# A change to a kernel

A Trainium2 kernel in raw Bass. Each change is traced through the code before it is run; then its result is given, and at the end why.

## The inputs

From the reference program:

~~~python
D_MODEL = 1024
BATCH = 1
SEQ = 1024
DEPTH = 1
CTX_LEN = 256
GRID_W = 64
HEAD_DIM = 64
HY_WIDTH = D_MODEL // 4
GQA_HEADS = (D_MODEL // 2) // HEAD_DIM
GQA_KV_HEADS = 2
NA_HEADS = (D_MODEL // 4) // HEAD_DIM
NA_KH = 8
NA_KW = 16
Q_BLOCK = 128
ROPE_THETA = 10000.0
HY_EMB_DIM = 33
HY_FILTER_WIDTH = 64
HY_SHORT = 3
HY_DECAY_TARGET = 1e-2
HY_FAST_DECAY = 0.3
HY_SLOW_DECAY = 1.5
FFN_HIDDEN = int(math.ceil(8 * D_MODEL / 3 / 256)) * 256
NORM_EPS = 1e-6
ATTN_SCALE = HEAD_DIM ** -0.5
HY_COLS = 3 * HY_WIDTH
GQA_Q_COLS = GQA_HEADS * HEAD_DIM
GQA_KV_COLS = GQA_KV_HEADS * HEAD_DIM
NA_COLS = NA_HEADS * HEAD_DIM
IN_COLS = HY_COLS + GQA_Q_COLS + 2 * GQA_KV_COLS + 3 * NA_COLS
MIX_WIDTH = HY_WIDTH + GQA_Q_COLS + NA_COLS
SPLIT_POINTS = [int(v) for v in np.cumsum([HY_COLS, GQA_Q_COLS, GQA_KV_COLS, GQA_KV_COLS, NA_COLS, NA_COLS])]
kernel_name = 'hybrid_hyena_gqa_natten_dit'
_drawn_inputs = setup_inputs
def setup_inputs(seed: int = 0) -> dict:
    key = jax.random.key(seed)
    ks = iter(jax.random.split(key, 32))
    def nrm(shape, s):
        return jax.random.normal(next(ks), shape, jnp.float32) * s
    D = D_MODEL
    L = DEPTH
    F = HY_FILTER_WIDTH
    return {
        'x': nrm((BATCH, SEQ, D), 1.0),
        'c': nrm((BATCH, D), 1.0),
        'ctx': nrm((BATCH, CTX_LEN, D), 1.0),
        'c_ctx': nrm((D,), 1.0),
        'w_mod': nrm((L, D, 6 * D), 0.5 * D ** -0.5),
        'b_mod': nrm((L, 6 * D), 0.02),
        'g_mix': 1.0 + nrm((L, D), 0.05),
        'g_ffn': 1.0 + nrm((L, D), 0.05),
        'w_in': nrm((L, D, IN_COLS), D ** -0.5),
        'w_out': nrm((L, MIX_WIDTH, D), MIX_WIDTH ** -0.5),
        'hy_conv_w': nrm((L, HY_SHORT, HY_COLS), 0.5),
        'hy_conv_b': nrm((L, HY_COLS), 0.02),
        'hy_f_w1': nrm((L, HY_EMB_DIM, F), HY_EMB_DIM ** -0.5),
        'hy_f_b1': nrm((L, F), 0.1),
        'hy_f_w2': nrm((L, F, F), F ** -0.5),
        'hy_f_b2': nrm((L, F), 0.1),
        'hy_f_w3': nrm((L, F, F), F ** -0.5),
        'hy_f_b3': nrm((L, F), 0.1),
        'hy_f_wout': nrm((L, F, 2 * HY_WIDTH), 0.05 * F ** -0.5),
        'hy_f_freq': 1.0 + nrm((L, F), 0.05),
        'hy_skip': nrm((L, HY_WIDTH), 0.5),
        'qk_g_q': 1.0 + nrm((L, HEAD_DIM), 0.05),
        'qk_g_k': 1.0 + nrm((L, HEAD_DIM), 0.05),
        'na_rpb': nrm((L, NA_HEADS, 2 * NA_KH - 1, 2 * NA_KW - 1), 0.1),
        'w_ffn_in': nrm((L, D, 2 * FFN_HIDDEN), D ** -0.5),
        'w_ffn_out': nrm((L, FFN_HIDDEN, D), FFN_HIDDEN ** -0.5),
        'g_final': 1.0 + nrm((D,), 0.05),
    }
def setup_inputs(seed=0):
    import zlib
    import numpy as np
    out = dict(_drawn_inputs(seed))
    spreads = {}
    factors = {'ctx': 3.983,
     'b_mod': 2.923,
     'g_mix': 8.0,
     'g_ffn': 28.336,
     'hy_conv_b': 8.0,
     'hy_f_b1': 8.0,
     'hy_f_b2': 6.84,
     'hy_f_b3': 4.65,
     'hy_f_freq': 8.0,
     'qk_g_q': 32.461,
     'qk_g_k': 31.427,
     'na_rpb': 200.0}
    for name, (base, spread) in spreads.items():
        noise = np.random.default_rng([zlib.crc32(name.encode()), seed]).standard_normal(out[name].shape)
        drawn = base * np.exp(spread * noise) if base else spread * noise
        out[name] = __import__('jax').numpy.asarray(drawn.astype(out[name].dtype))
    for name, factor in factors.items():
        out[name] = (out[name] * factor).astype(out[name].dtype)
    return out
~~~

## The kernel

This version passes the check below. Parts that the changes do not touch are left out, as marked.

~~~python
import math
from contextlib import ExitStack
import numpy as np
import concourse.bass as bass
import concourse.mybir as mybir
F32 = mybir.dt.float32
F16 = mybir.dt.float16
ACT = mybir.ActivationFunctionType
ALU = mybir.AluOpType
AX = mybir.AxisListType.X
P = 128
S, C, D = 1024, 256, 1024
NT, NC, KD = S // P, C // P, D // P
# ... lines 14 to 16 left out
GRID_W, ROWS, KH, KW = 64, 16, 8, 16
FH = 2816
KF = FH // P
# ... lines 20 to 24 left out
WS = 2.0 ** 8
HS = 2.0 ** -6
PSC = 2.0 ** 12
VS = 2.0 ** 4
GS = 2.0 ** -8
# ... lines 30 to 34 left out
V_BMOD, V_GMIX, V_GFFN, V_C, V_CC, V_CW, V_CB, V_SKIP = 0, 48, 56, 64, 72, 80, 98, 104
N_ROWS = 106
CHUNKS = (["mod"] * 8 + ["ff", "ff", "hy", "ff", "ff", "hy"] + ["late"] * 3 + ["hy"] + ["late"] * 9
          + ["fwd", "fwd", "late", "inv", "fwd", "late", "inv", "fwd", "late", "inv", "late", "inv"]
          + ["qkv"] * 6 + ["wo"] * 4 + ["fi"] * KF + ["fo"] * KF)
N_EARLY = CHUNKS.index("wo")
AS_IS = ("ff", "mod", "late", "fwd", "inv")
# ... lines 42 to 44 left out
def chunk_arrivals(c):
    return sum(1 + (CHUNKS[i] == "fi") for i in range(c + 1) if chunk_slot(i) == chunk_slot(c))
def chunk_before(c):
    return next((i for i in range(c - 1, -1, -1) if chunk_slot(i) == chunk_slot(c)), None)
# ... lines 49 to 55 stand in the diff
    names = "abcd"[:len(v.shape) - 1]
    return v if len(names) == 1 else v.rearrange(f"p {' '.join(names)} -> p ({' '.join(names)})")
def constants():
    pos = np.arange(S)
# ... lines 60 to 65 left out
    perm = np.concatenate([np.arange(0, S, 2), np.arange(1, S, 2)])
# ... lines 67 to 87 left out
    first = np.clip(w_ - KW // 2, 0, GRID_W - KW)[:, None]
# ... lines 89 to 106 left out
    def __init__(self, v, it=0):
        self.v, self.it, self.par, self.na = v, it, v % 2, v < HN * NT
# ... lines 109 to 122 left out
class Chain:
    def __init__(self, eng, sem):
        self.eng, self.sem, self.n = eng, sem, 0
    def step(self, ins):
        ins.then_inc(self.sem, 1)
        self.n = self.n + 1
    def wait(self):
        self.eng.wait_ge(self.sem, self.n)
    def enter(self, it, per):
        self.base = self.n
        self.per = per
        self.n = it * per + self.base
    def leave(self, count):
        self.n = self.base + count * self.per
def build(nc, io, cst, out):
    ctx = ExitStack()
    with ctx:
        sem = lambda name: ctx.enter_context(nc.semaphore(name))
        arena = ctx.enter_context(nc.sbuf_tensor("arena", [P, 207 * 256], F32))
# ... lines 142 to 147 stand in the diff
            v = arena[:, o:o + n]
            names = "abcd"[:len(shape)]
            if len(shape) > 1:
                v = v.rearrange(f"p ({' '.join(names)}) -> p {' '.join(names)}",
                                **{c: s for c, s in zip(names, shape)})
            return v
        def f16(kb, *shape):
            n = int(np.prod(shape))
            o = int(kb * 256)
            v = arena[:, o:o + n // 2].bitcast(F16)
            names = "abcd"[:len(shape)]
            if len(shape) > 1:
                v = v.rearrange(f"p ({' '.join(names)}) -> p {' '.join(names)}",
                                **{c: s for c, s in zip(names, shape)})
            return v
# ... lines 163 to 165 left out
        mod = f32(1.25, 48, 2)
        am = f32(1.625, 8, 2)
        af = f32(1.6875, 8, 2)
# ... lines 169 to 186 left out
        PSf = PS[:, :, :].rearrange("p a b -> p (a b)")
        RAW = lambda s: 4 + 8 * s
        Z = 108
# ... lines 190 to 193 left out
        hT = f16(68, 2, KD, S)
# ... lines 195 to 241 left out
        J = f32(20, 2, 18, GRID_W)
        bias = f32(36, 2, 5, 10, GRID_W)
        mixtok = f32(68, NT, 768)
        PT = f16(92, 2, 2, 10, P)
        oab = f32(36, NT, HQ, 2, HD)
        woS = [f16(Z + 59 + 8 * i, 2, 4, 512) for i in range(4)]
        mixT = f16(Z + 8, 2, 6, S)
        gate1 = f32(Z + 95, D)
        gate2 = f32(Z + 91, D)
# ... lines 251 to 262 stand in the diff
        small_in = sem("filter_network_in")
        rest_in = sem("rest_in")
        x_in = [sem(f"x_in{i}") for i in range(3)]
        raw_in = [sem(f"raw_in{i}") for i in range(4)]
        split_hi = sem("split_hi")
        split_lo = sem("split_lo")
# ... lines 269 to 293 left out
        hT_f = sem("h_modulated")
        hT_rdy = sem("h_split")
# ... lines 296 to 340 left out
        wo_mm = sem("output_projection")
        x1_rdy = sem("x1_ready")
        x1_sum = sem("x1_summed")
        x1_in = sem("x_again_in")
        sq1 = sem("x1_squares")
# ... lines 346 to 352 stand in the diff
        fi_lo = sem("gated_lo")
        fo_used = sem("ffn_out_chunk_used")
        fo_x = sem("x2_summed")
# ... lines 356 to 373 left out
        w_fo = io["w_ffn_out"][0].rearrange("(k p) n -> p k n", p=P)
        first = [
# ... lines 376 to 414 left out
        def arrived(eng, c, more=0):
            eng.wait_ge(raw_in[chunk_slot(c)], more * 16 + 16 * chunk_arrivals(c))
        def stacks(g, t, par):
# ... lines 418 to 425 left out
                n_q, o, s = (HQ, 0, 0) if g == 0 else (HN, 512, 128)
                v = stk[par][:, o:o + n_q * 128].rearrange("p (h a d) -> p h a d", h=n_q, a=2)
                out.append((v[:, :, 0], v[:, :, 1], nT[par][:, s:s + n_q * HD].rearrange("p (h d) -> p h d", d=HD)))
# ... lines 429 to 434 stand in the diff
                before = chunk_before(c)
                if before is not None:
                    kind = CHUNKS[before]
                    if kind in ("ff", "fwd"):
                        sp.wait_ge(spec_mm, n_of_kind(before, "ff", "fwd"))
                    elif kind == "inv":
                        sp.wait_ge(inv_mm, n_of_kind(before, "inv"))
                    elif kind == "mod":
                        sp.wait_ge(mod_used, n_of_kind(before, "mod"))
                    elif kind == "late":
                        sp.wait_ge(late_used, 2 * n_of_kind(before, "late"))
                    elif kind == "wo":
                        sp.wait_ge(wo_split, n_of_kind(before, "wo"))
                    else:
                        sp.wait_ge(split_lo, n_split(before))
                sp.dma_start(raw(c, *shape), src).then_inc(raw_in[chunk_slot(c)], 16)
            for dst, src in first:
                sp.dma_start(dst, src).then_inc(first_in, 16)
            n_of = dict.fromkeys(CHUNKS, 0)
            for c in range(N_EARLY):
# ... lines 455 to 464 left out
                kind = CHUNKS[c]
# ... lines 466 to 491 left out
            for h in range(HN):
                if h >= 2:
                    sp.wait_ge(bias_rdy, 5 * (h - 1))
                for a in range(2):
                    src = bass.AP(tensor=skew, offset=(h * 19 + 1 - a) * 64 * P + 63,
                                  ap=[[P - 1, 64], [64 * P, 18], [1, GRID_W]])
                    sp.dma_start(J[64 * a:64 * a + 64, h % 2], src).then_inc(J_in[h % 2], 16)
                if h == 1:
                    sp.wait_ge(pr_tc, NU)
                    for n in range(2):
                        sp.dma_start((gate1, gate2)[n], gates[n].partition_broadcast(P)).then_inc(gates_in, 16)
                    for n in range(2):
                        load(chunk_index("wo", n), w_out[:, 0:4, 512 * n:512 * n + 512], (4, 512))
            for n in range(2, 4):
                load(chunk_index("wo", n), w_out[:, 4:8, 512 * (n % 2):512 * (n % 2) + 512], (4, 512))
            sp.wait_ge(bias_add, NNA)
            for i in range(4):
                if i >= 2:
                    sp.wait_ge(oab_sum, 2 * i - 2)
                sp.dma_start(x1[:, 2 * i:2 * i + 2], x_rows[:, 2 * i:2 * i + 2]).then_inc(x1_in, 16)
            c0 = chunk_index("fi", 0)
            def load_fi(j, b):
                for g in range(2):
                    sp.dma_start(f32(RAW(b), KD, 2, P)[:, :, g], w_fi[:, :, bass.ds(j * P + g * FH, P)])\
                        .then_inc(raw_in[b], 16)
# ... lines 517 to 535 stand in the diff
            sp.wait_ge(out_done, 16 * NT)
        @block.gpsimd
        def _(pool):
# ... lines 539 to 541 left out
            own.wait()
            for i, (a, b) in enumerate(((0, 4), (4, 8), (8, 10))):
# ... lines 544 to 554 left out
            for h in range(HN):
# ... lines 556 to 563 left out
                for kind in range(5):
                    o = bias_shift(kind)
                    last = pool.tensor_tensor(bias[:, h % 2, kind], J[:, h % 2, o:o + 10],
                                              rmask[:, kind, :].unsqueeze(2).broadcast_to((P, 10, GRID_W)), ALU.add)
                    last.then_inc(bias_rdy, 1)
            for n in range(4):
# ... lines 570 to 574 left out
                if hy:
                    own.step(pool.tensor_scalar(r[:, 0:2], r[:, 0:2], WS / HS, None, ALU.mult))
                own.step(pool.tensor_scalar(r[:, hy:4], r[:, hy:4], WS, None, ALU.mult))
                own.wait()
                own.step(pool.tensor_copy(woS[n][:, 0], r))
                own.wait()
                pool.tensor_tensor(woS[n][:, 1], r, woS[n][:, 0], ALU.subtract).then_inc(wo_split, 1)
            for t in range(NT):
# ... lines 583 to 591 stand in the diff
        @block.tensor
        def _(pe):
            def mm(out, lhsT, rhs, start, stop):
                return pe.matmul(out, lhsT, rhs, start=start, stop=stop, skip_group_check=True)
# ... lines 596 to 604 left out
            def taps(nt):
# ... lines 606 to 608 left out
                mm(PS[:, 6 + nt % 2, :], fh[o:o + FW, t * P:t * P + P], fwo[o:o + FW], True, True).then_inc(taps_mm, 1)
# ... lines 610 to 743 left out
            def project(u, par, g, t, is_ctx, it=None):
# ... lines 745 to 750 left out
                pair = 0 if g == 0 else 2
# ... lines 752 to 818 left out
            def weigh(u):
# ... lines 820 to 822 left out
                for i, kt in enumerate(tiles):
# ... lines 824 to 827 left out
                    first, last = i == 0, i == len(tiles) - 1
# ... lines 829 to 889 left out
            with pe.Fori(0, 2) as it:
                for b in range(2):
                    pe.wait_ge(x1_rdy, it * 2 + b + 1)
                    project_out(it * 2 + 2 + b, b)
            def turn_x1(n):
                if n % KD == 0:
                    pe.wait_ge(xn1_rdy, (1, len(X1_PARTS))[n // KD])
                if n >= 4:
                    pe.wait_ge(hT_f, 20 + n - 3)
                turn_x(xn1, range(4), 4 + n % 4, n % KD)
            pe.wait_ge(x1_rdy, 5)
# ... lines 901 to 945 stand in the diff
                                for half in range(2):
                                    ins = mm(PS[:, 2 * t + half, :], prodT[:, part, k0 + kk, tok(4 * grp + t)],
                                             foS[s][:, o, kk, half * 512:half * 512 + 512],
                                             start and kk == 0 and part + o == 0, stop and kk == 1 and part == 1)
                    if stop:
# ... lines 951 to 957 stand in the diff
                pe.wait_ge(split_lo, n0)
                down(0, grp % 2, grp, True, False)
                with pe.Fori(0, 4) as it:
# ... lines 961 to 967 stand in the diff
        @block.scalar
        def _(act):
            for dst, src in small:
                act.dma_start(dst, src).then_inc(small_in, 16)
            def hi_of(c, dst):
                arrived(act, c)
                n = int(np.prod(dst.shape[2:]))
                src = f32(RAW(chunk_slot(c)), n)
                act.activation(flat(dst[:, 0]), src, ACT.Copy, scale=WS).then_inc(split_hi, 1)
            act.wait_ge(cols_rdy, 1)
            act.activation(silu_c.rearrange("p k n -> p n k"),
                           cols[:, V_C:V_C + 16].rearrange("p (n k) -> p n k", n=2), ACT.Silu).then_inc(silu_rdy, 1)
# ... lines 980 to 982 left out
            for t in range(10):
                if t == 8:
                    act.wait_ge(mod_used, 4)
                    act.copy(mrow[0:2, 0], PSf[0:2, 0:GW]).then_inc(mrow_rdy, 1)
                act.wait_ge(x_in[t // 4], 16)
                act.activation(f32(68 + 4 * t, D), xs[:, t], ACT.Square, accum_out=ss[:, t:t + 1]).then_inc(sq_done, 1)
# ... lines 989 to 997 left out
            for n in range(20):
# ... lines 999 to 1001 left out
                if n < 16:
                    f = n % KD
                    act.activation(htmp[:, n % 2], PS[:, n % 4], ACT.Identity, scale=am[:, f, 0:1],
                                   bias=mod[:, f, 0:1]).then_inc(hT_f, 1)
# ... lines 1006 to 1018 left out
            for ct in range(6):
# ... lines 1020 to 1023 left out
                act.activation(dst, PSf[:, 1024 * (ct % 2):1024 * (ct % 2) + 1024], ACT.Identity,
                               scale=cwb[:, 6 + ct:7 + ct], bias=cols[:, V_CB + ct:V_CB + ct + 1]).then_inc(hy_mid, 1)
# ... lines 1026 to 1041 left out
            def from_psum(u, it=0):
# ... lines 1043 to 1051 left out
                elif g == 1:
# ... lines 1053 to 1055 left out
                    act.activation(V[:, tt, 0:2, 0], ps[:, 128:256].rearrange("p (h d) -> p h d", h=2), ACT.Copy,
                                   scale=VS / WS).then_inc(pr_v, 1)
                else:
                    act.activation(nT[par][:, 0:256], ps[:, 0:256], ACT.Copy, scale=1 / WS)
                    act.activation(V[:, tt, 2:6, 0], ps[:, 256:512].rearrange("p (h d) -> p h d", h=4), ACT.Copy,
                                   scale=VS / WS).then_inc(pr_v, 1)
# ... lines 1062 to 1118 left out
            def exponentials(u):
# ... lines 1120 to 1127 left out
                act.activation(flat(Pb[:, u.par, 0:w]), PSf[:, 1536 * u.par:1536 * u.par + w * P], ACT.Exp,
                               bias=nmax[:, u.par:u.par + 1], accum_out=esum[:, u.v % 4:u.v % 4 + 1]).then_inc(s_exp, 1)
# ... lines 1130 to 1161 left out
            with act.Fori(0, NT - 1) as it:
# ... lines 1163 to 1166 left out
            scaled(Unit(NV - 1))
            for t in range(NT):
                act.wait_ge(mx_mm, t + 1)
# ... lines 1170 to 1178 stand in the diff
                    act.wait_ge(sq1, t)
# ... lines 1180 to 1223 stand in the diff
                act.wait_ge(fo_gated, it + base_c - c1 + 1)
                act.activation(flat(foS[s][:, 0]), f32(RAW(s), 2048), ACT.Copy, scale=WS).then_inc(split_hi, 1)
            def x2_square(t):
# ... lines 1227 to 1229 left out
                act.activation(osq, x1[:, t], ACT.Square, accum_out=ss[:, t:t + 1]).then_inc(fo_sq, 1)
            with act.Fori(0, 4) as it:
                for b in range(2):
                    act.wait_ge(fo_used, it * 2 + b + 1)
                    fo_hi(b, c1 + 2 + b, it * 2)
# ... lines 1235 to 1250 left out
        def _(dve):
            own = Chain(dve, dve_own)
            def lo_of(c, dst):
                n = int(np.prod(dst.shape[2:]))
                dve.wait_ge(split_hi, n_split(c))
                dve.scalar_tensor_tensor(flat(dst[:, 1]), f32(RAW(chunk_slot(c)), n), WS, flat(dst[:, 0]),
                                         ALU.mult, ALU.subtract).then_inc(split_lo, 1)
# ... lines 1258 to 1319 left out
            def split_h(n, f, hi, lo):
                dve.wait_ge(hT_f, n + 1)
                own.step(dve.tensor_copy(hi, f))
                own.wait()
                dve.tensor_tensor(lo, f, hi, ALU.subtract).then_inc(hT_rdy, 1)
# ... lines 1325 to 1544 left out
            def residual(t):
                dve.wait_ge(wo_mm, t + 1)
                dve.scalar_tensor_tensor(wtmp[:, t % 2], PSf[:, 1024 * (t % 2):1024 * (t % 2) + 1024], 1 / WS, gate1,
                                         ALU.mult, ALU.mult).then_inc(x1_rdy, 1)
                dve.wait_ge(x1_rdy, t + 1)
                dve.tensor_tensor(x1[:, t], x1[:, t], wtmp[:, t % 2], ALU.add).then_inc(x1_sum, 1)
            def mean1(n):
                a, b = X1_PARTS[n]
                dve.wait_ge(sq1, b)
                dve.tensor_scalar(ss[:, a:b], ss[:, a:b], 1.0 / D, EPS, ALU.mult, ALU.add).then_inc(ms1, 1)
            def normalise1(n):
                dve.wait_ge(rs1, n + 1)
                if n:
                    dve.wait_ge(hT_mm, 20 + KD)
                for t in range(*X1_PARTS[n]):
# ... lines 1560 to 1567 stand in the diff
                dve.scalar_tensor_tensor(mixT[:, 1, :, cut], PSf[:, o:o + 768].rearrange("p (f t) -> p f t", f=6),
                                         1 / (PSC * VS), mixT[:, 0, :, cut], ALU.mult, ALU.subtract).then_inc(mx_lo, 1)
            for t in range(4):
# ... lines 1571 to 1573 left out
            for t in range(NT):
                residual(t)
                if t == 0:
# ... lines 1577 to 1583 stand in the diff
                    normalise1(0)
                    for n in range(4):
                        split_h1(n)
                if t == 6:
                    mean1(1)
                    for n in range(4, 8):
                        split_h1(n)
# ... lines 1591 to 1619 stand in the diff
                w = f32(RAW(s), 2, D)
# ... lines 1621 to 1629 stand in the diff
                dve.scalar_tensor_tensor(flat(foS[s][:, 1]), f32(RAW(s), 2048), WS, flat(foS[s][:, 0]),
                                         ALU.mult, ALU.subtract).then_inc(split_lo, 1)
            def gate_out(t):
                dve.wait_ge(fo_mm, t + 1)
                dve.tensor_tensor(x1[:, t], x1[:, t], PSf[:, 1024 * (t % 4):1024 * (t % 4) + 1024], ALU.add)\
                    .then_inc(fo_x, 1)
            def mean_out(t):
                dve.wait_ge(fo_sq, t + 1)
                dve.tensor_scalar(ss[:, t:t + 1], ss[:, t:t + 1], 1.0 / D, EPS, ALU.mult, ALU.add).then_inc(fo_ms, 1)
            def norm_out(t):
                dve.wait_ge(fo_rs, t + 1)
                dve.scalar_tensor_tensor(x1[:, t], x1[:, t], rs[:, t:t + 1], gfin, ALU.mult, ALU.mult).then_inc(fo_y, 1)
            with dve.Fori(0, 4) as it:
                for b in range(2):
# ... lines 1644 to 1649 stand in the diff
            gate_out(2)
            gate_out(3)
            dve.wait_ge(gf_in, 16)
# ... lines 1653 to 1657 left out
            with dve.Fori(0, 4) as it:
# ... lines 1659 to 1684 left out
~~~

## The check

Each version is built for the chip and then run in the instruction-level simulator with its race detector on. The run must end, and the outputs must be finite and agree with the reference within bounds. A version can fail by a data race, a semaphore race, a deadlock, NaN or inf, wrong values, a read of memory that it has not written, or a refusal by the build. The simulator fills memory that was never written with NaN and refuses most reads of bytes that still belong to an earlier tile. The race detector takes semaphore waits and drains, with what follows from them, as order. Queue order serves between TensorE's matmuls and transposes, except in the row-tile case below; on another engine it does not order a compute instruction's write after an earlier compute instruction's read, whatever the distance. It also counts as data races, when nothing orders them, two engines on one PSUM bank and 32-partition quadrant, reads included; two matmuls from different row tiles of one tiling mode into one bank and quadrant; and two Pool instructions in which different Q7 cores both read or both write the same 16 partitions, the cores being counted from each operand's start partition. A wait on an engine's compute instruction covers its earlier compute instructions. Most reads of SBUF or PSUM bytes last written under another tensor's name are refused, padding included.

## Change 1, to the kernel above

~~~diff
--- before.py
+++ after.py
@@ -49,7 +49,14 @@
 def n_of_kind(c, *kinds):
     return sum(k in kinds for k in CHUNKS[:c + 1])
 def n_split(c):
-    return sum(k not in AS_IS and k != "wo" for k in CHUNKS[:c + 1])
+    return sum(k not in AS_IS and k not in ("wo", "fi") for k in CHUNKS[:c + 1])
+STEPS = [(p, b) for two in (("P1", "P2"), ) for b in range(2) for p in two]
+STEPS += [(p, b) for p in ("P5", "P6", "P7", "P3", "P4") for b in range(2)]
+NSTEP = len(STEPS)
+RING = 7
+SUMS = ("P5", "P7", "P6", "P3")
+def step_of(p, b):
+    return STEPS.index((p, b))
 def chunk_index(kind, n):
     return [i for i, k in enumerate(CHUNKS) if k == kind][n]
 def flat(v):
@@ -142,6 +149,7 @@
         PS = ctx.enter_context(nc.psum_tensor("PS", [P, 8, 512], F32))
         skew = nc.dram_tensor("skewed_bias_rows", (HN, 19, 64, P), F32, kind="Internal")
         gates = nc.dram_tensor("gates", (2, D), F32, kind="Internal").ap()
+        x1_kept = nc.dram_tensor("x1_rows", (P, NT, D), F32, kind="Internal").ap()
         def f32(kb, *shape):
             n = int(np.prod(shape))
             o = int(kb * 256)
@@ -251,12 +259,16 @@
         x1 = f32(20, NT, D)
         xn1 = f32(Z + 32, 4, D)
         wtmp = f32(Z + 49, 2, D)
-        h2tmp = f32(100, 2, 512)
-        fiS = [f16(52, 2, 8, 256), f16(60, 2, 8, 256)]
+        F11, F21 = f32(20, 4, 512), f32(28, 4, 512)
+        F12, F22 = f32(Z + 60, 4, 512), f32(Z + 68, 4, 512)
+        T4s, T2s, T3s = f16(20, 4, 2, 512), f16(36, 4, 2, 512), f16(44, 4, 2, 512)
+        aS = [f16(52 + 2 * i, 2, 4, P) for i in range(RING)]
+        S1 = [f32(66, 4, P), f32(Z + 88, 4, P)]
+        gated1 = [f32(Z + 95, 512), f32(Z + 97, 512)]
+        gated2 = [f32(100, 512), f32(102, 512)]
+        up2 = [f32(104, 512), f32(106, 512)]
         foS = [f16(52, 2, 2, 1024), f16(60, 2, 2, 1024)]
         prodT = f16(Z, 2, KF, S)
-        sg = f32(100, S)
-        pr = f32(104, S)
         gfin = f32(68, D)
         osq = f32(88, D)
         first_in = sem("first_small_in")
@@ -346,7 +358,23 @@
         ms1 = sem("x1_mean_square")
         rs1 = sem("x1_inverse_root")
         xn1_rdy = sem("x1_normalised")
+        x1_out = sem("x1_stored")
+        x1_back = sem("x1_again_in")
+        t1_split = sem("t1_split")
+        t2_f = sem("t2_summed")
+        t2_split = sem("t2_split")
+        t3_f = sem("t3_summed")
+        t3_split = sem("t3_split")
+        t4_f = sem("t4_summed")
+        t4_split = sem("t4_split")
+        b22_split = sem("b22_split")
+        t_hi = sem("late_blocks_hi")
+        s_rdy = sem("weight_sums_ready")
+        blk_hi = sem("weight_block_hi")
+        blk_lo = sem("weight_block_lo")
         fi_mm = sem("ffn_in_product")
+        fi_snap = sem("partial_sum_copied")
+        fi_sum = sem("products_summed")
         fi_s = sem("silu_done")
         fi_p = sem("gated")
         fi_hi = sem("gated_hi")
@@ -429,6 +457,13 @@
             return out
         def tok(t):
             return bass.ds(t * P, P)
+        def weight_block(p, b):
+            w = f32(RAW(b), KD, 2, P)
+            return {"P1": w[:, 0:4, 0], "P2": w[:, 4:8, 0], "P5": S1[b], "P6": w[:, 0:4, 0], "P7": w[:, 0:4, 1],
+                    "P3": w[:, 4:8, 0], "P4": w[:, 4:8, 1]}[p]
+        BANK = {"X": (0, 2), "Y": (1, 3), "Z": (4, 5)}
+        KEPT = {"P1": "X", "P6": "X", "P7": "X", "P4": "X", "P2": "Y", "P5": "Z", "P3": "Z"}
+        NPAIR = KF // 2
         @block.sync
         def _(sp):
             def load(c, src, shape):
@@ -517,19 +552,34 @@
             for b in range(2):
                 sp.wait_ge(wo_split, 3 + b)
                 load_fi(b, b)
-            with sp.Fori(0, KF // 2 - 1) as it:
+            for t in range(NT):
+                sp.wait_ge(x1_sum, t + 1)
+                sp.dma_start(x1_kept[:, t], x1[:, t]).then_inc(x1_out, 16)
+            with sp.Fori(0, NPAIR - 1) as it:
                 for b in range(2):
-                    sp.wait_ge(split_lo, it * 2 + n_split(c0 + b))
+                    sp.wait_ge(blk_lo, it * NSTEP + step_of("P4", b) + 1)
                     load_fi(it * 2 + 2 + b, b)
             c1 = chunk_index("fo", 0)
-            for grp in range(2):
-                with sp.Fori(0, 5) as it:
-                    for b in range(2):
-                        s = (grp + b) % 2
-                        sp.wait_ge(split_lo, it * 2 + n_split(c1 + grp * 11 + b - 2))
-                        sp.dma_start(f32(RAW(s), 2, D), w_fo[:, bass.ds(it * 4 + 2 * b, 2), :]).then_inc(raw_in[s], 16)
-                sp.wait_ge(split_lo, n_split(c1 + grp * 11 + 8))
-                sp.dma_start(f32(RAW(grp), 2, D), w_fo[:, 20:22, :]).then_inc(raw_in[grp], 16)
+            def load_fo(s, k):
+                sp.dma_start(f32(RAW(s), 2, D), w_fo[:, bass.ds(k, 2), :]).then_inc(raw_in[s], 16)
+            for b in range(2):
+                sp.wait_ge(blk_lo, (NPAIR - 1) * NSTEP + step_of("P4", b) + 1)
+                load_fo(b, 2 * b)
+            sp.wait_ge(fi_mm, NPAIR * NSTEP)
+            for i in range(4):
+                sp.dma_start(x1[:, 2 * i:2 * i + 2], x1_kept[:, 2 * i:2 * i + 2]).then_inc(x1_back, 16)
+            with sp.Fori(0, 4) as it:
+                for b in range(2):
+                    sp.wait_ge(split_lo, it * 2 + n_split(c1 + b))
+                    load_fo(b, it * 4 + 4 + 2 * b)
+            sp.wait_ge(split_lo, n_split(c1 + 8))
+            load_fo(0, 20)
+            with sp.Fori(0, 5) as it:
+                for b in range(2):
+                    sp.wait_ge(split_lo, it * 2 + n_split(c1 + 11 + b - 2))
+                    load_fo(1 - b, it * 4 + 2 * b)
+            sp.wait_ge(split_lo, n_split(c1 + 19))
+            load_fo(1, 20)
             for t in range(NT):
                 sp.wait_ge(fo_y, t + 1)
                 sp.dma_start(out_rows[:, t], x1[:, t]).then_inc(out_done, 16)
@@ -583,9 +633,46 @@
                 pool.wait_ge(o_rdy, NNA + HQ * (t + 1))
                 pool.tensor_tensor(mixtok[:, t, 0:HQ * HD].rearrange("p (h d) -> p h d", h=HQ), oab[:, t, :, 0],
                                    oab[:, t, :, 1], ALU.add).then_inc(oab_sum, 1)
+            def weight_sum(p, b, pair=0, first=False):
+                w, at = f32(RAW(b), KD, 2, P), pair * NSTEP
+                a11, a12, a21, a22 = w[:, 0:4, 0], w[:, 4:8, 0], w[:, 0:4, 1], w[:, 4:8, 1]
+                n = SUMS.index(p)
+                if p == "P5":
+                    pool.wait_ge(raw_in[b], pair * 32 + 16 * chunk_arrivals(chunk_index("fi", b)))
+                    if not first:
+                        pool.wait_ge(blk_lo, at + step_of("P5", b) + 1 - NSTEP)
+                    ins = pool.tensor_tensor(S1[b], a21, a22, ALU.add)
+                else:
+                    pool.wait_ge(s_rdy, pair * 8 + 2 * (n - 1) + b + 1)
+                    if p == "P7":
+                        ins = pool.tensor_tensor(a21, a11, a21, ALU.subtract)
+                    elif p == "P6":
+                        pool.wait_ge(blk_lo, at + step_of("P1", b) + 1)
+                        ins = pool.tensor_tensor(a11, S1[b], a11, ALU.subtract)
+                    else:
+                        pool.wait_ge(blk_lo, at + step_of("P2", b) + 1)
+                        ins = pool.tensor_tensor(a12, a12, a11, ALU.subtract)
+                ins.then_inc(s_rdy, 1)
             for n, (a, b) in enumerate(X1_PARTS):
                 pool.wait_ge(ms1, n + 1)
                 pool.tensor_tensor(rs[:, a:b], ss[:, a:b], neghalf[:, a:b], ALU.pow).then_inc(rs1, 1)
+            for n, p in enumerate(SUMS):
+                for b in range(2):
+                    if p == "P5" and b == 1:
+                        pool.wait_ge(wo_mm, NT)
+                    weight_sum(p, b, 0, True)
+            for i in range(4):
+                pool.wait_ge(hT_f, 32 + i + 1)
+                pool.wait_ge(t1_split, i + 1)
+                pool.tensor_tensor(F12[:, i], F22[:, i], F12[:, i], ALU.subtract).then_inc(t3_f, 1)
+            for i in range(4):
+                pool.wait_ge(t2_f, i + 1)
+                pool.wait_ge(hT_rdy, 24 + i + 1)
+                pool.tensor_tensor(F21[:, i], F21[:, i], F11[:, i], ALU.subtract).then_inc(t4_f, 1)
+            with pool.Fori(0, NPAIR - 1) as it:
+                for p in SUMS:
+                    for b in range(2):
+                        weight_sum(p, b, it + 1)
             for t in range(NT):
                 pool.wait_ge(fo_ms, t + 1)
                 pool.tensor_tensor(rs[:, t:t + 1], ss[:, t:t + 1], neghalf[:, 0:1], ALU.pow).then_inc(fo_rs, 1)
@@ -901,45 +988,74 @@
             project_out(6, 0, {6: lambda: turn_x1(0), 7: lambda: [turn_x1(n) for n in (1, 2, 3)]})
             pe.wait_ge(x1_rdy, 6)
             project_out(7, 1, {k: (lambda n=n: turn_x1(n)) for k, n in ((2, 4), (3, 5), (4, 6), (5, 7))})
-            def hidden(b, halves=(0, 1), before=None):
-                w = fiS[b]
-                for gu in range(2):
-                    for k in range(KD):
-                        if before:
-                            before(gu, k)
-                        for part, others in ((0, (0, 1)), (1, (0,))):
-                            for o in others:
-                                for half in halves:
-                                    ins = mm(PS[:, 4 * b + 2 * gu + half, :], w[:, part, k, gu * P:gu * P + P],
-                                             hT[:, o, k, half * 512:half * 512 + 512],
-                                             k == 0 and part + o == 0, k == KD - 1 and part == 1)
-                if 1 in halves:
-                    ins.then_inc(fi_mm, 1)
-            def beside_second_half(gu, k):
-                if k == 0:
-                    pe.wait_ge(x1_rdy, NT - 1 + gu)
-                if gu == 0:
+            def operand(p, part, k):
+                if p in ("P1", "P2"):
+                    return hT[:, part, k + (4 if p == "P2" else 0), 0:512]
+                if p in ("P5", "P3"):
+                    return hT[:, part, k + (4 if p == "P3" else 0), 512:1024]
+                return {"P6": T2s, "P7": T3s, "P4": T4s}[p][:, k, part]
+            def ready_at_first(p, k):
+                if p == "P1":
                     pe.wait_ge(hT_rdy, 20 + k + 1)
+                elif p == "P2":
+                    pe.wait_ge(hT_rdy, 24 + k + 1)
+                elif p == "P5":
+                    pe.wait_ge(t1_split, k + 1)
+                elif p == "P6":
+                    pe.wait_ge(t2_split, k + 1)
+                elif p == "P7":
+                    pe.wait_ge(t3_split, k + 1)
+                elif p == "P3":
+                    pe.wait_ge(b22_split, k + 1)
                 else:
-                    turn_x1(8 + k)
-            base = n_split(chunk_index("fi", 0))
-            pe.wait_ge(split_lo, base + 1)
-            hidden(0, (0,), beside_second_half)
-            pe.wait_ge(hT_f, 36)
-            hidden(1, (0,))
-            hidden(0, (1,), lambda gu, k: pe.wait_ge(hT_rdy, 28 + k + 1) if gu == 0 else None)
-            hidden(1, (1,))
-            with pe.Fori(0, KF // 2 - 1) as it:
-                for b in range(2):
-                    pe.wait_ge(split_lo, it * 2 + base + 2 + b)
-                    pe.wait_ge(fi_p, it * 2 + b + 1)
-                    hidden(b)
+                    pe.wait_ge(t4_split, k + 1)
+            def product(p, b, pair=0, first=False):
+                n = step_of(p, b)
+                w, out = aS[n % RING], PS[:, BANK[KEPT[p]][b], :]
+                pe.wait_ge(blk_lo, pair * NSTEP + n + 1)
+                if p == "P1":
+                    if first:
+                        pe.wait_ge(x1_rdy, NT - 1 + b)
+                    else:
+                        pe.wait_ge(fi_p, pair * 4 + 2 * b + 2 - 4)
+                elif p == "P2" and not first:
+                    pe.wait_ge(fi_sum, pair * 6 + b + 1 - 6)
+                elif p == "P5":
+                    if first:
+                        pe.wait_ge(hT_f, 33 + b)
+                    else:
+                        pe.wait_ge(fi_sum, pair * 6 + 4 + b + 1 - 6)
+                elif p == "P6":
+                    pe.wait_ge(fi_snap, pair * 6 + b + 1)
+                elif p == "P7":
+                    pe.wait_ge(fi_snap, pair * 6 + 4 + b + 1)
+                elif p == "P3":
+                    pe.wait_ge(fi_snap, pair * 6 + 2 + b + 1)
+                elif p == "P4":
+                    pe.wait_ge(fi_sum, pair * 6 + 2 + b + 1)
+                for k in range(4):
+                    if first:
+                        ready_at_first(p, k)
+                    for part, other in ((0, 0), (0, 1), (1, 0)):
+                        ins = mm(out, w[:, part, k, :], operand(p, other, k),
+                                 p in ("P1", "P2", "P5") and k == 0 and part + other == 0,
+                                 p in ("P4", "P2", "P3") and k == 3 and part == 1)
+                ins.then_inc(fi_mm, 1)
+            for n, (p, b) in enumerate(STEPS):
+                if n in (2, 3):
+                    for i in range(4):
+                        turn_x1(4 * n + i)
+                product(p, b, 0, True)
+            with pe.Fori(0, NPAIR - 1) as it:
+                for n, (p, b) in enumerate(STEPS):
+                    product(p, b, it + 1)
             def down(k0, s, grp, start, stop):
                 for t in range(4):
                     if start and grp:
                         pe.wait_ge(fo_x, t + 1)
-                    elif start and t == 2:
-                        pe.wait_ge(fi_p, KF)
+                    elif start and t < 2:
+                        pe.wait_ge(fi_p, 4 * NPAIR - 2 + 2 * t)
+                        pe.wait_ge(fi_sum, 6 * NPAIR)
                     for kk in range(2):
                         for part, others in ((0, (0, 1)), (1, (0,))):
                             for o in others:
@@ -951,7 +1067,7 @@
                         ins.then_inc(fo_mm, 1)
                 if not stop:
                     ins.then_inc(fo_used, 1)
-            pe.wait_ge(fi_lo, KF - 1)
+            pe.wait_ge(fi_lo, 4 * NPAIR - 4)
             base = n_split(chunk_index("fo", 0))
             for grp in range(2):
                 n0 = base + 11 * grp
@@ -961,7 +1077,7 @@
                     for b in range(2):
                         pe.wait_ge(split_lo, it * 2 + n0 + 1 + b)
                         down(it * 4 + 2 + 2 * b, (grp + 1 + b) % 2, grp, False, False)
-                pe.wait_ge(fi_lo, KF)
+                pe.wait_ge(fi_lo, 4 * NPAIR)
                 for b in range(2):
                     pe.wait_ge(split_lo, n0 + 9 + b)
                     down(18 + 2 * b, (grp + 1 + b) % 2, grp, False, b == 1)
@@ -1170,9 +1286,19 @@
                 o = 2048 + 1024 * (t % 2)
                 act.activation(mixT[:, 0, :, t * P:t * P + P], PSf[:, o:o + 768].rearrange("p (f t) -> p f t", f=6),
                                ACT.Copy, scale=1 / (PSC * VS)).then_inc(mx_hi, 1)
+            def block_hi(n, pair=0, first=False):
+                pair, n = pair + n // NSTEP, n % NSTEP
+                p, b = STEPS[n]
+                if p in SUMS:
+                    act.wait_ge(s_rdy, pair * 8 + 2 * SUMS.index(p) + b + 1)
+                else:
+                    act.wait_ge(raw_in[b], pair * 32 + 16 * chunk_arrivals(chunk_index("fi", b)))
+                if not first:
+                    act.wait_ge(fi_mm, pair * NSTEP + n + 1 - RING)
+                act.activation(aS[n % RING][:, 0], weight_block(p, b), ACT.Copy, scale=WS).then_inc(blk_hi, 1)
             act.wait_ge(bias_add, NNA)
-            for b in range(2):
-                hi_of(chunk_index("fi", b), fiS[b])
+            for n in range(4):
+                block_hi(n, 0, True)
             def x1_square(t):
                 act.wait_ge(x1_sum, t + 1)
                 if t:
@@ -1180,44 +1306,96 @@
                 act.activation(f32(104, D), x1[:, t], ACT.Square, accum_out=ss[:, t:t + 1]).then_inc(sq1, 1)
             def modulate1(n):
                 act.wait_ge(hT_mm, 20 + n + 1)
-                if n >= 2:
-                    act.wait_ge(hT_rdy, 20 + n - 1)
+                if n == 0:
+                    act.wait_ge(x1_out, 64)
+                if n == 8:
+                    act.wait_ge(wo_mm, NT)
                 f = n % KD
-                act.activation(h2tmp[:, n % 2], PS[:, 4 + n % 4], ACT.Identity, scale=af[:, f, 0:1],
-                               bias=mod[:, 24 + f, 0:1]).then_inc(hT_f, 1)
+                act.activation(((F11, F21), (F12, F22))[n // KD][f // 4][:, f % 4], PS[:, 4 + n % 4], ACT.Identity,
+                               scale=af[:, f, 0:1], bias=mod[:, 24 + f, 0:1]).then_inc(hT_f, 1)
+            def snap(p, b, pair=0, first=False):
+                act.wait_ge(fi_mm, pair * NSTEP + step_of(p, b) + 1)
+                if p == "P1":
+                    if first:
+                        act.wait_ge(x1_rdy, NT)
+                    else:
+                        act.wait_ge(fi_lo, pair * 4 + 3 + b - 4)
+                elif p == "P5" and not first:
+                    act.wait_ge(fi_lo, pair * 4 + b + 1 - 4)
+                elif not first:
+                    act.wait_ge(fi_p, pair * 4 + 2 * b + 1 - 4)
+                act.copy({"P1": gated1, "P5": up2, "P6": gated2}[p][b], PS[:, BANK[KEPT[p]][b]]).then_inc(fi_snap, 1)
+            def silu(which, b, pair=0):
+                act.wait_ge(fi_sum, pair * 6 + 4 * which + b + 1)
+                buf = (gated1, gated2)[which][b]
+                act.activation(buf, buf, ACT.Silu, scale=1 / WS).then_inc(fi_s, 1)
+            def gated_hi(which, b, pair=0):
+                act.wait_ge(fi_p, pair * 4 + 2 * b + 2 - which)
+                act.copy(prodT[:, 0, pair * 2 + b, 512 * which:512 * which + 512], (gated1, up2)[which][b])\
+                    .then_inc(fi_hi, 1)
             for t in range(NT):
                 x1_square(t)
                 if t in (5, 6):
                     for n in range(4 * (t - 5), 4 * (t - 5) + 4):
                         modulate1(n)
-            for n in range(8, 16):
+            for n in range(4, 7):
+                block_hi(n, 0, True)
+            for n in range(8, 12):
                 modulate1(n)
-            def silu(b, j, first=False):
-                act.wait_ge(fi_mm, j + 1)
+            snap("P1", 0, 0, True)
+            for n in range(12, 16):
+                modulate1(n)
+            snap("P1", 1, 0, True)
+            block_hi(7)
+            block_hi(8)
+            for i in range(4):
+                act.wait_ge(t3_f, i + 1)
+                if i == 0:
+                    act.wait_ge(x1_out, 16 * NT)
+                    act.wait_ge(xn1_rdy, 3)
+                act.copy(T3s[:, i, 0], F12[:, i]).then_inc(t_hi, 1)
+            for i in range(4):
+                act.copy(hT[:, 0, 4 + i, 512:1024], F22[:, i]).then_inc(t_hi, 1)
+            for i in range(4):
+                act.wait_ge(t4_f, i + 1)
+                act.wait_ge(t2_split, i + 1)
+                act.copy(T4s[:, i, 0], F21[:, i]).then_inc(t_hi, 1)
+            def pair_steps(pair, first=False, last=False):
                 if not first:
-                    act.wait_ge(fi_p, j)
-                act.activation(sg, PSf[:, 2048 * b:2048 * b + 1024], ACT.Silu, scale=1 / WS).then_inc(fi_s, 1)
-            def gated_hi(j):
-                act.wait_ge(fi_p, j + 1)
-                act.copy(prodT[:, 0, j, :], pr).then_inc(fi_hi, 1)
-            act.wait_ge(hT_rdy, 36)
-            c0 = chunk_index("fi", 0)
+                    snap("P1", 0, pair)
+                    gated_hi(0, 1, pair - 1)
+                    block_hi(7, pair)
+                    block_hi(8, pair)
+                    snap("P1", 1, pair)
+                silu(0, 0, pair)
+                block_hi(9, pair)
+                block_hi(10, pair)
+                silu(0, 1, pair)
+                block_hi(11, pair)
+                snap("P5", 0, pair, first)
+                block_hi(12, pair)
+                for n in range(6, NSTEP):
+                    if n == 6:
+                        snap("P5", 1, pair, first)
+                    if n < 8:
+                        snap("P6", n - 6, pair, first)
+                    if n in (11, 12):
+                        silu(1, n - 11, pair)
+                    if n in (12, 13):
+                        gated_hi(1, n - 12, pair)
+                    if n == 13:
+                        gated_hi(0, 0, pair)
+                    if not last or n + RING < NSTEP:
+                        block_hi(n + RING, pair)
+            pair_steps(0, True)
+            with act.Fori(0, NPAIR - 2) as it:
+                pair_steps(it + 1)
+            pair_steps(NPAIR - 1, False, True)
+            gated_hi(0, 1, NPAIR - 1)
             for b in range(2):
-                silu(b, b, b == 0)
-                hi_of(c0 + 2 + b, fiS[b])
-                gated_hi(b)
-            with act.Fori(0, KF // 2 - 2) as it:
-                for b in range(2):
-                    silu(b, it * 2 + 2 + b)
-                    act.wait_ge(raw_in[b], it * 32 + 16 * chunk_arrivals(c0 + 4 + b))
-                    act.activation(flat(fiS[b][:, 0]), f32(RAW(b), 2048), ACT.Copy, scale=WS).then_inc(split_hi, 1)
-                    gated_hi(it * 2 + 2 + b)
-            for b in range(2):
-                silu(b, KF - 2 + b)
                 act.wait_ge(fo_gated, b + 1)
+                act.wait_ge(fi_mm, NPAIR * NSTEP - 3 * (1 - b))
                 hi_of(chunk_index("fo", b), foS[b])
-                gated_hi(KF - 2 + b)
-            act.wait_ge(fi_mm, KF)
             act.dma_start(gfin, io["g_final"].partition_broadcast(P)).then_inc(gf_in, 16)
             c1 = chunk_index("fo", 0)
             def fo_hi(s, base_c, it=0):
@@ -1560,8 +1738,12 @@
                     ins = dve.tensor_scalar(xn1[:, t % 4], x1[:, t], rs[:, t:t + 1], None, ALU.mult)
                 ins.then_inc(xn1_rdy, 1)
             def split_h1(n):
-                f, o = n % KD, 512 * (n // KD)
-                split_h(20 + n, h2tmp[:, n % 2], hT[:, 0, f, o:o + 512], hT[:, 1, f, o:o + 512])
+                split_h(20 + n, (F11, F21)[n // 4][:, n % 4], hT[:, 0, n, 0:512], hT[:, 1, n, 0:512])
+            def block_lo(n, pair=0):
+                pair, n = pair + n // NSTEP, n % NSTEP
+                dve.wait_ge(blk_hi, pair * NSTEP + n + 1)
+                dve.scalar_tensor_tensor(aS[n % RING][:, 1], weight_block(*STEPS[n]), WS, aS[n % RING][:, 0],
+                                         ALU.mult, ALU.subtract).then_inc(blk_lo, 1)
             def low_mix(t):
                 dve.wait_ge(mx_hi, t + 1)
                 o, cut = 2048 + 1024 * (t % 2), slice(t * P, t * P + P)
@@ -1577,7 +1759,8 @@
                     for i in range(4, NT):
                         low_mix(i)
                 if 2 <= t < 4:
-                    lo_of(chunk_index("fi", t - 2), fiS[t - 2])
+                    block_lo(2 * t - 4)
+                    block_lo(2 * t - 3)
                 if t == 4:
                     mean1(0)
                 if t == 5:
@@ -1591,29 +1774,94 @@
                     normalise1(1)
             mean1(2)
             normalise1(2)
-            for n in range(8, 16):
-                split_h1(n)
-            def gated(b, j, first=False):
-                dve.wait_ge(fi_s, j + 1)
+            for n in range(4, 7):
+                block_lo(n)
+            for i in range(4):
+                dve.wait_ge(hT_f, 28 + i + 1)
+                dve.wait_ge(hT_rdy, 20 + i + 1)
+                own.step(dve.tensor_tensor(F11[:, i], F12[:, i], F11[:, i], ALU.subtract))
+                own.wait()
+                own.step(dve.tensor_copy(hT[:, 0, i, 512:1024], F11[:, i]))
+                own.wait()
+                dve.tensor_tensor(hT[:, 1, i, 512:1024], F11[:, i], hT[:, 0, i, 512:1024], ALU.subtract)\
+                    .then_inc(t1_split, 1)
+            dve.wait_ge(x1_out, 96)
+            for i in range(4):
+                dve.wait_ge(hT_f, 32 + i + 1)
+                dve.wait_ge(t1_split, i + 1)
+                dve.tensor_tensor(F11[:, i], F22[:, i], F11[:, i], ALU.subtract).then_inc(t2_f, 1)
+                dve.wait_ge(t2_f, i + 1)
+                own.step(dve.tensor_copy(T2s[:, i, 0], F11[:, i]))
+                own.wait()
+                dve.tensor_tensor(T2s[:, i, 1], F11[:, i], T2s[:, i, 0], ALU.subtract).then_inc(t2_split, 1)
+            def add(buf, b, pair, n, psum):
+                dve.wait_ge(fi_mm, pair * NSTEP + n + 1)
+                dve.tensor_tensor(buf[b], psum, buf[b], ALU.add).then_inc(fi_sum, 1)
+            def gate_sum(which, b, pair=0):
+                p = ("P2", "P3")[which]
+                dve.wait_ge(fi_snap, pair * 6 + 4 * which + b + 1)
+                add((gated1, gated2)[which], b, pair, step_of(p, b), PS[:, BANK[KEPT[p]][b]])
+            def up_sum(b, pair=0):
+                dve.wait_ge(fi_snap, pair * 6 + 2 + b + 1)
+                add(up2, b, pair, step_of("P7", b), PS[:, BANK["X"][b]])
+            def gated(which, b, pair=0):
+                dve.wait_ge(fi_s, pair * 4 + 2 * which + b + 1)
+                if which:
+                    out, up = up2[b], up2[b]
+                else:
+                    dve.wait_ge(fi_mm, pair * NSTEP + step_of("P4", b) + 1)
+                    out, up = gated1[b], PS[:, BANK["X"][b]]
+                dve.scalar_tensor_tensor(out, up, GS / WS, (gated1, gated2)[which][b], ALU.mult, ALU.mult)\
+                    .then_inc(fi_p, 1)
+            def gated_lo(which, b, pair=0):
+                dve.wait_ge(fi_hi, pair * 4 + 2 * (1 - which) + b + 1)
+                cut = prodT[:, :, pair * 2 + b, 512 * which:512 * which + 512]
+                dve.tensor_tensor(cut[:, 1], (gated1, up2)[which][b], cut[:, 0], ALU.subtract).then_inc(fi_lo, 1)
+            block_lo(7)
+            block_lo(8)
+            for i in range(12):
+                dve.wait_ge(t_hi, i + 1)
+                if i < 4:
+                    hi, lo, f, done = T3s[:, i, 0], T3s[:, i, 1], F12[:, i], t3_split
+                elif i < 8:
+                    hi, lo, f, done = hT[:, 0, i, 512:1024], hT[:, 1, i, 512:1024], F22[:, i - 4], b22_split
+                else:
+                    hi, lo, f, done = T4s[:, i - 8, 0], T4s[:, i - 8, 1], F21[:, i - 8], t4_split
+                dve.tensor_tensor(lo, f, hi, ALU.subtract).then_inc(done, 1)
+            def pair_steps(pair, first=False, last=False):
                 if not first:
-                    dve.wait_ge(fi_lo, j)
-                dve.scalar_tensor_tensor(pr, PSf[:, 2048 * b + 1024:2048 * b + 2048], GS / WS, sg, ALU.mult, ALU.mult)\
-                    .then_inc(fi_p, 1)
-            def gated_lo(j):
-                dve.wait_ge(fi_hi, j + 1)
-                dve.tensor_tensor(prodT[:, 1, j, :], pr, prodT[:, 0, j, :], ALU.subtract).then_inc(fi_lo, 1)
-            c0 = chunk_index("fi", 0)
-            for b in range(2):
-                gated(b, b, b == 0)
-                lo_of(c0 + 2 + b, fiS[b])
-                gated_lo(b)
-            with dve.Fori(0, KF // 2 - 2) as it:
-                for b in range(2):
-                    gated(b, it * 2 + 2 + b)
-                    dve.wait_ge(split_hi, it * 2 + n_split(c0 + 4 + b))
-                    dve.scalar_tensor_tensor(flat(fiS[b][:, 1]), f32(RAW(b), 2048), WS, flat(fiS[b][:, 0]),
-                                             ALU.mult, ALU.subtract).then_inc(split_lo, 1)
-                    gated_lo(it * 2 + 2 + b)
+                    block_lo(7, pair)
+                    gated_lo(0, 1, pair - 1)
+                    gate_sum(0, 0, pair)
+                    block_lo(8, pair)
+                    block_lo(9, pair)
+                    gate_sum(0, 1, pair)
+                else:
+                    gate_sum(0, 0, pair)
+                    gate_sum(0, 1, pair)
+                    block_lo(9, pair)
+                for n in range(3, NSTEP):
+                    if n in (8, 9):
+                        up_sum(n - 8, pair)
+                    if n in (10, 11):
+                        gate_sum(1, n - 10, pair)
+                    if n == 11:
+                        gated(1, 0, pair)
+                    if n in (12, 13):
+                        gated(0, n - 12, pair)
+                    if not last or n + RING < NSTEP:
+                        block_lo(n + RING, pair)
+                    if n == 12:
+                        gated(1, 1, pair)
+                        gated_lo(1, 0, pair)
+                    if n == 13:
+                        gated_lo(1, 1, pair)
+                        gated_lo(0, 0, pair)
+            pair_steps(0, True)
+            with dve.Fori(0, NPAIR - 2) as it:
+                pair_steps(it + 1)
+            pair_steps(NPAIR - 1, False, True)
+            gated_lo(0, 1, NPAIR - 1)
             c1 = chunk_index("fo", 0)
             def fo_gate(s, base_c, it=0):
                 dve.wait_ge(raw_in[s], it * 8 + 16 * chunk_arrivals(base_c))
@@ -1621,9 +1869,8 @@
                 dve.tensor_tensor(w, w, gate2.unsqueeze(1).broadcast_to((P, 2, D)), ALU.mult).then_inc(fo_gated, 1)
             for b in range(2):
                 fo_gate(b, c1 + b)
-                gated(b, KF - 2 + b)
+            for b in range(2):
                 lo_of(chunk_index("fo", b), foS[b])
-                gated_lo(KF - 2 + b)
             def fo_lo(s, base_c, it=0):
                 fo_gate(s, base_c, it)
                 dve.wait_ge(split_hi, it + n_split(base_c))
@@ -1644,6 +1891,7 @@
                     fo_lo(b, c1 + 2 + b, it * 2)
             for m in (10, 11):
                 fo_lo(m % 2, c1 + m)
+            dve.wait_ge(x1_back, 64)
             gate_out(0)
             gate_out(1)
             fo_lo(0, c1 + 12)
~~~

### Trace

1. Hunks, in order.
- `n_split` drops "fi"; `STEPS`, `NSTEP` = 14, `RING` = 7 and `SUMS` are new.
- A DRAM tensor `x1_kept` is added.
- Buffers (KiB): F11 20-28, F21 28-36, F12 168-176, F22 176-184, T4s 20-28, T2s 36-44, T3s 44-52, aS 52-66, S1 66-68 and 196-198, gated1 203-207, gated2 100-104, up2 104-108.
- About 17 semaphores are added.
- SP: stores x1, paces fi and fo loads, reloads x1.
- Pool: weight sums, T3 and T4. PE: seven products per pair in banks X(0,2), Y(1,3), Z(4,5).
- ACT and DVE: block splits, snaps, sums, gating. `x1_back` is waited before `gate_out(0)`.

2. Algebra. With a11, a12 (gate) and a21, a22 (up), the sums are S1 = a21+a22, a21 := a11-a21, a11 := S1-a11, a12 := a12-(S1-a11). On the token side T1 = F12-F11, T2 = F22-T1, T3 = F22-F12, and `F21[:, i], F21[:, i], F11[:, i], ALU.subtract` gives B21-T2. X gathers P1+P6+P7+P4 = up, first half. Gated1 is P1+P2. Gated2 is (P1+P6) + Z(P5+P3). Up2 is P5 + X after P7. These are Winograd's four outputs, and `512 * which` puts each half in the right columns. Values hold.

3. Are the weight sums ordered? P7 waits `s_rdy` for P5 of the same b, P6 for P7, and P3 for P6. P6 also waits blk_lo of P1 and P3 waits blk_lo of P2, so a11 and a12 are split before being overwritten. Pair 1 rewrites S1[b] after `raw_in`, whose load waited blk_lo of P4 (13 or 14), later than P6's use. S1[1] lies on woS[3] (191-199); `pool.wait_ge(wo_mm, NT)` closes it.

4. Ring. Block 7 goes to slot 0 and waits fi_mm 1; block 13 waits fi_mm 7; block 14 (next P1, b 0) waits fi_mm 8 and the load released by blk_lo 13. Every wait points backwards in PE order.

5. PSUM, first pair. P1 b 0 waits x1_rdy 7: residual 6 has read banks 0,1. For b 1 it is 8, covering banks 2,3. P5 waits hT_f 33+b, so modulates 12 and 13 have read banks 4 and 5. Middle pair: P1 waits fi_p 4·pair-2+2b, which is `gated(0, b)` in the order (1,0),(0,0),(1,1),(0,1). P2 waits fi_sum b+1 of the previous pair, P5 waits 4+b+1. P6 waits the P1 snap, P7 the P6 snap, P3 the P5 snap, P4 `up_sum`. No bank is shared unordered here.

6. Deadlock, first pair. PE turns 8-11 before step 2 and 12-15 before step 3. Turn 12 waits hT_f 29, met by ACT's modulate 8. `snap("P1", 0)` needs only fi_mm 1 and x1_rdy 8. DVE's `block_lo` 4-6 needs blk_hi 7, hence s_rdy 5, hence blk_lo 1. It progresses. Steady end: ACT at n = 12 issues silu(1,1) (fi_sum 6, from DVE n = 11), gated_hi(1,0) (fi_p 1, n = 11), then block_hi 19; DVE's block_lo 19 follows. At n = 13, gated_hi(1,1) needs fi_p 3, which DVE issues after block_lo 19. No cycle. Next pair: snap P1 b 0 needs fi_lo 3, from DVE n = 13; gated_lo(0,1) precedes the gate sums.

7. Tail. foS[0] (52-60) covers aS 0-3, last read at step 10, and fi_mm 151 covers that. foS[1] waits 154. `down` waits fi_p 42 and 44 and fi_sum 66 before banks 0-5. Loads m = 2..21 use k = 2m, or 2(m-11) in the second group, in slot m%2; the split_lo numbers fit the new `n_split`.

8. The new x1 store remains. F11 and F21 lie on x1 tiles 0-3, T2s on tiles 4-5, T3s on 6-7. SP runs, for t = 0..7, `sp.wait_ge(x1_sum, t + 1)` and `sp.dma_start(x1_kept[:, t], x1[:, t]).then_inc(x1_out, 16)`. Eight DMAs raise one semaphore, and nothing holds DMA t+1 back until DMA t has completed.

9. What do partial waits on it see? `if n == 0: act.wait_ge(x1_out, 64)` runs after `x1_square(5)`, so x1_sum is at least 6. SP may then have issued stores 0..5, all in flight. The 64 is meant to be stores 0-3. The Trainium skill's DMA page says completion is not FIFO per issuing engine, that a semaphore counts up to 16 engines finishing independently, and that two in-flight DMAs on one semaphore can let a wait for the earlier one pass on the later one's increments. Stores 1-4 can give 64, or a mix with only 15 increments from store 0.

10. Does another wait close it? For modulate 0, `hT_mm` comes from the PE transposes of xn1, and x1_sum from DVE; neither follows the stores. SP waits on nothing of `x1_out` between stores. So F11 may be written over tile 0 while its store still reads it, and a wrong row would then come back through `x1_back`. The same holds for `dve.wait_ge(x1_out, 96)` ahead of T2s when store 6 or 7 is out. `act.wait_ge(x1_out, 16 * NT)` is a full count and sound; through t_hi, t3_split and fi_mm 154 it also orders the reload. `x1_back` is waited at its full 64. The printed x input uses one semaphore per part (`x_in[i]`), and ring slots reload only after consumption, so neither has this form. How the waits on `x1_in` stand is in left-out lines.

11. In-place T writes. T4s[:, i] sits exactly on F11[:, i]; ACT waits t4_f (Pool's read) and t2_split (DVE's read). T1 over F11 waits `hT_rdy` 20+i+1. T3 over F12 waits t1_split. These close.

12. Weighing. Algebra, ring, banks and reload hold. One fault stands: 64 and 96 are partial counts on a semaphore shared by up to eight in-flight stores, so different increments can meet the waits. The first met is ACT's 64, ahead of the overlapping write. The forecast is a semaphore race, with the overwrite of x1 under its store as the data-race face of the same fault. Some doubt remains as to whether stores on one queue are taken as ordered.

Verdict before the run: it fails with a semaphore race (chance of passing: 30 in 100).

### Result

The version failed with a semaphore race.

~~~text
SemaphoreRace: Activation (I-7813) waits for semaphore $193 x1_stored >= 64, which can be met by SP (I-200) (incremented it to 16), SP (I-202) (incremented it to 32), SP (I-204) (incremented it to 48), SP (I-206) (incremented it to 64) and also by SP (I-204) (incremented it to 48), SP (I-206) (incremented it to 64), SP (I-208) (incremented it to 80), SP (I-210) (incremented it to 96): on hardware the wait may pass after either.
~~~

## Trying a fix

Steps 8 to 10 found this fault. The message's Activation wait is ACT's `x1_out` wait for 64 in `modulate1(0)`; SP I-200 to I-206 are stores 0-3, I-208 and I-210 stores 4 and 5. DVE's wait for 96 has the same slip. SP must hold stores 4 and 6 until those counts are reached.

~~~diff
--- before.py
+++ after.py
@@ -555,4 +555,6 @@
             for t in range(NT):
                 sp.wait_ge(x1_sum, t + 1)
+                if t in (4, 6):
+                    sp.wait_ge(x1_out, 16 * t)
                 sp.dma_start(x1_kept[:, t], x1[:, t]).then_inc(x1_out, 16)
             with sp.Fori(0, NPAIR - 1) as it:
~~~

SP's wait for 64 comes when only stores 0-3 exist, and its wait for 96 when only stores 0-5 do. Every later increment then follows the ones that ACT and DVE count, so neither wait can be met otherwise. SP waits only for its own issued stores, so no cycle appears, and no count or space changes. The remaining risk is a second race in the long change, hidden until now; the handoffs recounted in the trace make that the smaller chance. Chance of passing: 80 in 100.

The patched version passed the check.

The pass confirms that the race on `x1_stored` is gone, though the patched version was not run on a chip. The patch cures the fault: each partial count is complete before a later store is issued. It gives up the overlap of store 4 with stores 0 to 3, and of store 6 with 4 and 5. "SP must hold stores 4 and 6" is too strong: a semaphore per group of stores, each waited in full, would also do.

## Why change 1 failed

An increment that a wait did not count is safe when it is ordered after the wait or after the increments that it counted; here stores 4 and 5 were neither. The Trainium skill's DMA page adds that an intermediate count does not identify which data has moved. Before the change x1 stayed in its tiles, so no store of x1 had to finish before those bytes were reused. On a chip, fast engines' later increments could fill 64 while a slow one still read an early tile (not run).

The trace in hindsight. The forecast was right. Steps 8 to 10 decided it.

Step 9's "Stores 1-4 can give 64" is false for a chip if store 0 is left out: both sides have 128 partitions, so each store uses 16 engines, and each engine's increments are strongly ordered. Step 9's mix of partial counts is the real case.

Step 1's "seven products per pair" is the count for one chunk: a pair of chunks runs `NSTEP` = 14, as step 7's 154 = 11 x 14 assumes. The result settles step 12's doubt: for this wait the checker does not take the increments of these stores as ordered by their queue. The patched version keeps both partial counts, 64 and 96, and passes because SP issues the later stores only after them. Step 10 left `x1_in` to unseen lines.

To carry over. When a change saves tiles by several DMAs on one semaphore and then reuses their bytes in stages, check for each partial wait that every increment it does not count is ordered after the wait or after the increments that it counts; otherwise hold the later DMAs back or give each stage its own semaphore.
